# A change to a kernel

A Trainium2 kernel in raw Bass. Each change is traced through the code before it is run; then its result is given, and at the end why.

## The inputs

From the reference program:

~~~python
D_MODEL = 1024
BATCH = 1
SEQ = 512
DEPTH = 2
N_META = 16
MLA_HEADS = 8
Q_LORA = 384
KV_LORA = 256
QK_NOPE = 64
QK_ROPE = 32
V_HEAD = 64
ROPE_THETA = 10000.0
Q_BLOCK = 128
HG_HEADS = 4
HG_KDIM = 128
HG_VDIM = 128
HG_CHUNK = 64
D_FF = 2816
EPS = 1e-6
NEG_BIG = -1e30
F_MIN = 1e-20
MLA_WIDTH = MLA_HEADS * V_HEAD
HG_FWIDTH = HG_HEADS * HG_KDIM
HG_WIDTH = HG_HEADS * HG_VDIM
IN_SPLITS = (Q_LORA, KV_LORA, QK_ROPE, HG_FWIDTH, HG_FWIDTH, HG_WIDTH, HG_WIDTH, D_MODEL, D_MODEL)
D_IN = sum(IN_SPLITS)
DEPTH_2 = 1
SSM_WIDTH = D_MODEL // 2
SSM_GROUP = 16
SSM_GROUPS = SSM_WIDTH // SSM_GROUP
SSM_STATE = 64
N_HEADS = 8
HEAD_DIM = 64
ATTN_WIDTH = N_HEADS * HEAD_DIM
KV_DIM = HEAD_DIM
IDX_HEADS = 4
IDX_DIM = 64
INDEX_TOPK = 256
N_BRANCH = 2
D_FF_2 = -(-8 * D_MODEL // (3 * 256)) * 256
RMS_EPS = 1e-6
DT_MIN = 1e-3
DT_MAX = 1e-1
IN_SIZES = (SSM_WIDTH, ATTN_WIDTH, KV_DIM, KV_DIM, IDX_HEADS * IDX_DIM, IDX_DIM, IDX_HEADS, N_BRANCH * D_MODEL)
def setup_inputs(seed=0):
    out = dict(first_inputs(seed))
    for name, value in second_inputs(seed + 1).items():
        if name != "x":
            out[name + "_2"] = value
    return out
def setup_inputs(seed=0):
    import zlib
    import numpy as np
    out = dict(_drawn_inputs(seed))
    spreads = {}
    factors = {'ffn1_norm': 3.308,
     'mix_norm': 3.058,
     'q_norm': 8.0,
     'kv_norm': 8.0,
     'hg_lb_raw': 2.827,
     'hg_norm': 4.759,
     'ffn2_norm': 3.972,
     'norm1_g_2': 4.723,
     'A_re_2': 64.0,
     'A_im_2': 36.392,
     'log_dt_2': 36.976,
     'B_re_2': 51.296,
     'B_im_2': 51.168,
     'C_re_2': 51.352,
     'C_im_2': 51.816,
     'b_glu_2': 44.317,
     'q_norm_g_2': 8.0,
     'k_norm_g_2': 8.0,
     'idx_k_norm_g_2': 7.672,
     'norm2_g_2': 3.569}
    for name, (base, spread) in spreads.items():
        noise = np.random.default_rng([zlib.crc32(name.encode()), seed]).standard_normal(out[name].shape)
        drawn = base * np.exp(spread * noise) if base else spread * noise
        out[name] = __import__('jax').numpy.asarray(drawn.astype(out[name].dtype))
    for name, factor in factors.items():
        out[name] = (out[name] * factor).astype(out[name].dtype)
    return out
~~~

## The kernel

This version passes the check below. Parts that the changes do not touch are left out, as marked.

~~~python
from contextlib import ExitStack
import itertools
import numpy as np
import concourse.bass as bass
from concourse import mybir
F32 = mybir.dt.float32
F32R = mybir.dt.float32r
I32 = mybir.dt.int32
ALU = mybir.AluOpType
ACT = mybir.ActivationFunctionType
AX = mybir.AxisListType.X
P = 128
# ... lines 13 to 25 left out
FT = DFF // P
# ... lines 27 to 34 left out
PLAIN = 4
BLOCK = 4
W_PAIRS = FT - PLAIN
W_TAIL = FT - 4 * BLOCK
DOWNS = (2,) * 15 + (1, 1, 0)
assert len(DOWNS) == W_PAIRS and sum(DOWNS) == 4 * KD
W_KT = [KD] * (2 * PLAIN) + [x for nd in DOWNS for x in [KD, KD] + [BLOCK] * nd] + [W_TAIL] * KD
W_UNITS = len(W_KT)
W_FIRST = 2 * PLAIN
# ... lines 44 to 68 left out
SPL, PAIRS = 4, 2
# ... lines 70 to 100 left out
def build(nc, a, out):
    with ExitStack() as ctx:
        place = [16512]
        def at(name, shape, dt=F32, offset=None):
            n = int(np.prod(shape[1:])) * 4
            o = place[0] if offset is None else offset
            if offset is None:
# ... lines 108 to 152 left out
        SH = at("SH", [P, 4 * 512], F32R, orr + 16 * T1 * 4)
        SL = at("SL", [P, 4 * 512], F32R, orr + 16 * T1 * 4 + 8192)
# ... lines 155 to 163 left out
        pair = [ctx.enter_context(nc.psum_tensor(f"pair{i}", [P, 2, 512], F32)) for i in range(PAIRS)]
        aux = ctx.enter_context(nc.psum_tensor("aux", [P, 4, 512], F32))
        aux45, aux67 = aux[:, 0:2, :], aux[:, 2:4, :]
        sb = [pair[i][:, 1, :] for i in range(2)]
        bank = [aux45[:, 0, :], aux45[:, 1, :], aux67[:, 0, :], aux67[:, 1, :]]
# ... lines 169 to 171 left out
        S = {n: ctx.enter_context(nc.semaphore(n)) for n in ("apart warm s5v_in gate_sig gates_in split_hi split_done gemm_done evacuated norm_act x_ready ss_done rms_done rstd_ok "
                  "w_prod w_own w_p1 w_read w_gate w_up w_free w_sum w_hi w_lo w_x w_t w_thi w_tlo silu_done a_done ahi_done a_ready sig_done m_done mhi_done m_ready consts_in params_in "
# ... lines 174 to 182 left out
        def landed(l, k, i=0):
            return ((B2 // SPL + k // SPL if l is None else l * (LAYER // SPL) + k // SPL) + i + 1) * 16
        def U(l, k, i=0):
            return (B2 + k if l is None else l * LAYER + k) + i * 4
# ... lines 187 to 190 left out
        def psum_pair(k, th):
            if 2 * th == SEQ:
                return halves(pair[k % PAIRS][:, 0, :], th)
            return pair[k % PAIRS][:, :, 0:th]
        def tm(i, n=T1):
            return tmp[:, i * T1:i * T1 + n]
        GS, US, A32, SG, SQ, SQA = range(6)
        SQ2 = (SQ, GS)
        ROPED = (SQ, SQA, A32)
        HSQ, HRMS = (SQ, SQA, SG, US), GS
# ... lines 201 to 248 left out
        negq = [negr[:, 64 * i * (i + 1):64 * (i + 1) * (i + 2)] for i in range(4)]
        negm = [negt[:, 64 * i * (i + 1):64 * (i + 1) * (i + 2)] for i in range(4)]
        gates1 = gat[:, :].rearrange("p (m t) -> p m t", t=T1)
        gates2 = gat[:, 0:2 * KD * SEQ].rearrange("p (m t) -> p m t", t=SEQ)
        hgv = [gst[:, 0, :], gst[:, 1, :], negt[:, 0:T1], negt[:, T1:2 * T1]]
        HK4 = 512
        def wt32(th):
            return R[:, 8 * T1:8 * T1 + 16 * th].rearrange("p (n k t) -> p n k t", n=4, k=4)
        def wth(th):
            return TH[:, 0:16 * th].rearrange("p (n k t) -> p n k t", n=4, k=4)
# ... lines 259 to 264 stand in the diff
            k, m = W_FIRST + 4 * 12, 0
            for t in range(12, W_PAIRS):
                yield t, k, range(m, m + DOWNS[t])
                k, m = k + 2 + DOWNS[t], m + DOWNS[t]
        class Plan:
            def __init__(self, steps, slices, units):
                self.slices, self.units = slices, units
                self.tiles = [(k, kt, kk) for k, kt in units for kk in range(kt)]
                self.parts, self.done, at = [], [], 0
                for n in range(steps):
# ... lines 275 to 343 left out
        at1 = [Attn(TT1, f"mla{l}", (aux45, pair[1]), int(l == DEPTH - 1)) for l in range(DEPTH)]
# ... lines 345 to 355 left out
        block = ctx.enter_context(nc.Block())
        @block.sync
        def _(sp):
            def load(l, k, src, kt, i=0):
                sp.wait_ge(S["gemm_done"], U(l, k, i) + 1)
                apart(sp)
                sp.dma_start(raw[:, k % SPL, 0:kt * P].rearrange("p (k m) -> p k m", k=kt), src).then_inc(raw_loaded[k % SPL], 16)
            def cols(w, l, k0, kt, c0):
                if l is None:
# ... lines 365 to 368 left out
            def ffn(l, ub, gate, up, down, up0):
                f0, k = 0, ub
                for nf in SEGS:
                    with sp.Fori(0, nf // 2) as i:
                        for j in range(2):
                            f, kj = f0 + j, k + 2 * j
                            load(l, kj, cols(gate, l, 0, KD, f * P + i * (2 * P)), KD, i)
                            load(l, kj + 1, cols(up, l, 0, KD, up0 + f * P + i * (2 * P)), KD, i)
# ... lines 377 to 382 left out
            def ffn_w(l, ub, gate, up, down, up0, hold=False):
                for j in range(PLAIN):
                    load(l, ub + 2 * j, cols(gate, l, 0, KD, j * P), KD)
                    if hold and j == 0:
                        sp.wait_ge(h_in[3], 16)
                    load(l, ub + 2 * j + 1, cols(up, l, 0, KD, up0 + j * P), KD)
                for g in range(1, 4):
                    k = ub + W_FIRST + 16 * (g - 1)
                    with sp.Fori(0, 4) as i:
                        load(l, k, cols(up, l, 0, KD, up0 + BLOCK * g * P + i * P), KD, i)
                        load(l, k + 1, cols(gate, l, 0, KD, BLOCK * g * P + i * P), KD, i)
                        for j in range(2):
                            load(l, k + 2 + j, cols(down, l, BLOCK * (g - 1), BLOCK, j * P + i * (2 * P)), BLOCK, i)
                for t, k, ms in singles():
                    load(l, ub + k, cols(up, l, 0, KD, up0 + (PLAIN + t) * P), KD)
                    load(l, ub + k + 1, cols(gate, l, 0, KD, (PLAIN + t) * P), KD)
                    for j, m in enumerate(ms):
# ... lines 400 to 434 left out
        @block.gpsimd
        def _(pool):
            pool.sem_inc(S["gemm_done"], SPL)
            pool.sem_inc(S["evacuated"], PAIRS)
            pool.sem_inc(S["w_prod"], 5)
            pool.sem_inc(S["w_free"], 1)
            def split(l, k, kt, i=0, kp=None):
                kp = kt if kp is None else kp
                pool.wait_ge(S["split_hi"], U(l, k, i) + 1)
# ... lines 444 to 446 left out
                ins.then_inc(S["split_done"], 1)
# ... lines 448 to 451 left out
            def split_half(l, k, i):
                s = k % SPL
                pool.wait_ge(S["split_hi"], U(l, k, i) + 1)
                nc.gpsimd.tensor_tensor(wl[:, s, HK4:2 * HK4], raw[:, s, HK4:2 * HK4], wh[:, s, HK4:2 * HK4].bitcast(F32),
                                        ALU.subtract).then_inc(S["split_done"], 1)
            def turn(l, k, n, i, nd=2):
                pool.wait_ge(S["w_sum"], n * 2 + 2)
                split(l, k, KD, i)
                split_half(l, k + 1, i)
                for j in range(nd):
                    split(l, k + 2 + j, BLOCK, i)
            def ffn_w(l, ub, fs):
                for j in range(2 * PLAIN):
                    split(l, ub + j, KD)
                n0 = W_PAIRS * fs
                for g in range(1, 4):
                    with pool.Fori(0, 4) as i:
                        turn(l, ub + W_FIRST + 16 * (g - 1), n0 + 4 * (g - 1) + i, i)
                for t, k, ms in singles():
                    turn(l, ub + k, n0 + t, 0, len(ms))
# ... lines 472 to 549 left out
        @block.tensor
        def _(pe):
            def gemm(l, k, kt, xs, th, i=0, ready=None, t0=0, sums=None, part=None, alone=False):
                whole = part is None
                part = range(kt) if whole else part
                if part[0] == 0:
                    pe.wait_ge(S["split_hi"], U(l, k, i) + 1)
                    pe.wait_ge(S["evacuated"], U(l, k, i) + (PAIRS if alone else 1))
                s = k % SPL
                pp = pair[0 if alone else k % PAIRS]
                terms = ((wh, xs[0]), (wh, xs[1]), (wl, xs[0]))
                def term(kk, n):
                    w, x = terms[n]
                    if n == 2 and kk == 0:
                        pe.wait_ge(S["split_done"], U(l, k, i) + 1)
# ... lines 565 to 570 left out
                if whole and ready is None:
# ... lines 572 to 574 left out
                else:
                    for kk in part:
# ... lines 577 to 579 left out
                        if ready is not None:
                            pe.wait_ge(*ready(kk))
                        if sums is not None and kk == kt - 1:
# ... lines 583 to 586 left out
                if part[-1] == kt - 1:
                    mm.then_inc(S["gemm_done"], 1)
            def norm_sum(t, T, pa=aux45, sq=SQA):
                pe.wait_ge(S["consts_in"], 16)
                pe.wait_ge(S["x_ready"], t)
                for h in range(2):
                    mm = nc.tensor.matmul(pa[:, h, 0:T // 2], ones, tm(sq)[:, h * (T // 2):(h + 1) * (T // 2)],
                                          start=True, stop=True)
                mm.then_inc(S["ss_done"], 1)
            def norm_sum_2(pa, sq, last):
                for n, x in enumerate((sq, last)):
                    pe.wait_ge(*((S["sq_ok"], KD - 1), (S["sq_act"], KD))[n])
# ... lines 599 to 605 stand in the diff
                    return [lambda kk, w=w: w[:, at + kk * P:at + kk * P + P] for w in (hi, lo)]
                def tokens(k0, half):
                    return [lambda kk, x=x: x[:, k0 + kk, rows[half]] for x in (xh, xl)]
                def combined(m):
                    return [lambda kk, x=x: x[:, m, kk, :] for x in (wth(th), wtl(th))]
                def product(b, w, x, lo=None):
                    for t, (u, y) in enumerate(((w[0], x[0]), (w[0], x[1]), (w[1], x[0]))):
# ... lines 613 to 643 stand in the diff
                th = T // 2
                for j in range(2 * PLAIN):
                    gemm(l, ub + j, KD, (xh, xl), th,
                         ready=(lambda kk: (S["x_ready"], x0 + kk + 1)) if j == 0 else None,
                         sums=((norm_sum, (nrm, T)),) if j == 0 else None)
                n0 = W_PAIRS * fs
                def block(g):
                    o = tiles_of(g)
                    return (ah[:, o:o + BLOCK, :], al[:, o:o + BLOCK, :]), fi * FT + BLOCK * (g + 1)
                for g in range(1, 4):
# ... lines 654 to 660 stand in the diff
                        for kk in part:
                            if j == 0:
                                pe.wait_ge(S["a_ready"], fi * FT + 4 * BLOCK + kk + 1)
                            gemm(l, k + j, W_TAIL, (ah, al), th, part=(kk,))
                for j in range(2, KD):
                    gemm(l, k + j, W_TAIL, (ah, al), th)
            def ffn(l, ub, fi, x0, T, nrm):
                th = T // 2
                k, f0 = ub, 0
# ... lines 670 to 700 left out
            def attention(A, lhs_q, rhs_k, v_of, mask_of, between=None, after=None, tail=None):
                tt, sm = A.tt, A.sem
                ctr = {"r": 0}
                def scores(n):
# ... lines 705 to 712 left out
                    if h == 0 and A is at2:
# ... lines 714 to 716 left out
                    for b, c0, c1 in parts:
                        mm = nc.tensor.matmul(b[0:sz, 0:c1 - c0], lhs_q(h, st, sz), rhs_k(h, c0, c1), start=True, stop=mask_of(i, c0, c1)[2] is None)
                        m0, m1, msk = mask_of(i, c0, c1)
                        if msk is not None:
# ... lines 721 to 728 left out
                def turn(n):
                    i, h = A.at(n)
                    st, sz = tt[i]
                    pe.wait_ge(sm["p_done"], n + 1)
                    apart(pe)
                    round_free()
                    for x, c in enumerate(A.chunks[n]):
                        ks, kn = tt[c]
                        mm = nc.tensor.transpose(A.turned(n, x, kn, sz), pbuf[n % 2][0:sz, ks:ks + kn], ident[0:sz, 0:sz])
                    mm.then_inc(sm["pt_done"], 1)
                    if A.last(n):
                        nc.tensor.transpose(A.shared(n), pmeta[0:sz, 128 * (i % 2):128 * (i % 2) + 128], ident).then_inc(sm["mt_done"], 1)
# ... lines 741 to 745 left out
                def values(n):
# ... lines 747 to 753 left out
                    own = sorted(A.chunks[n])
                    for x in own:
                        ks, kn = tt[x]
                        mm = nc.tensor.matmul(bank[3][0:sz, h * 64:h * 64 + 64], ptbuf[n % 2][0:kn, x, 0:sz], v_of(x, kn, h),
                                              start=x == own[0] and (h == 0 or i == 0 or not A.meta), stop=x == i and (i == 0 or not A.meta))
# ... lines 759 to 769 left out
                for n in range(A.n):
                    if n + 1 < A.n:
                        scores(n + 1)
                    if between is not None:
                        between(n)
                    turn(n)
                    if after is not None:
                        after(n)
# ... lines 778 to 782 left out
                if tail is not None:
                    tail(0)
                turn_out(len(tt) - 1)
                if tail is not None:
                    tail(1)
            def v_turns(src, base, tiles=range(len(TT1)), free=None):
                for i in tiles:
# ... lines 790 to 793 left out
                    if i == 1 and free is not None:
# ... lines 795 to 798 left out
            for l in range(DEPTH):
# ... lines 800 to 811 left out
                def rotate(u, pa=aux45, src=SG):
                    pe.wait_ge(S["evacuated"], U(l, u) + 1 + PAIRS)
# ... lines 814 to 846 left out
                def first_gate(x):
                    if x == 0:
                        pe.wait_ge(S["evacuated"], U(l, U_GATE) + PAIRS)
                        gemm(l, U_GATE, KD, (xh, xl), T // 2, t0=t0)
                pe.wait_ge(S["evacuated"], U(l, U_HG) + PAIRS)
# ... lines 852 to 972 left out
            for j in range(13 + EARLY):
                gemm(None, U_IN2 + j, KD, (xh, xl), th,
                     ready=(lambda kk: (S["x_ready"], x2 - KD + kk + 1)) if j == 0 else None,
                     sums=((norm_sum_2, (aux45, SQA, SQ2[1])), (norm_sum_2, (aux67, A32, US))) if j == 0 else None)
                if j == KI + 1:
                    norm2(0)
                if j == VW + 1:
                    pe.wait_ge(S["evacuated"], U(None, U_IN2 + VW) + 1 + PAIRS)
# ... lines 981 to 997 left out
            pe.wait_ge(S["evacuated"], U(None, U_IN2 + 12) + 1 + PAIRS)
            def gate2(g, part=None):
                if part is None:
# ... lines 1001 to 1032 left out
            def more2(n, slot):
                for k, kt, kk in PLAN2.parts[n][slot]:
                    if k < U_GLU:
                        xs = (xh, xl)
                    elif k < U_PROJ2:
                        xs = (ah, al)
                        pe.wait_ge(S["gl_ready"], kk + 1)
                    else:
                        xs = (ah[:, 4:8, :], al[:, 4:8, :])
                        pe.wait_ge(S["yo_ready"], DEPTH * 8 + kk + 1)
                    gemm(None, k, kt, xs, th, part=(kk,))
# ... lines 1044 to 1051 left out
        @block.scalar
        def _(act):
# ... lines 1054 to 1058 left out
            def hi(l, k, i, n, n0=0):
                act.wait_ge(raw_loaded[k % SPL], landed(l, k, i))
                nc.scalar.activation(wh[:, k % SPL, n0:n], raw[:, k % SPL, n0:n], ACT.Copy).then_inc(S["split_hi"], 1)
            def ahead(l, k, i=0, turns=1):
                kts = KT2 if l is None else KT1[l] + W_KT[:AHEAD]
# ... lines 1064 to 1068 left out
            def prep(src, gain, hi, T, sq=SQ):
                nc.scalar.activation(tm(sq, T), src, ACT.Square)
                nc.scalar.activation(hi, src, ACT.Copy, scale=gain).then_inc(S["norm_act"], 1)
# ... lines 1072 to 1079 left out
            def w_his(n, x, done):
                act.wait_ge(S["w_sum"], n * 2 + x + 1)
                act.wait_ge(S["w_prod"], done)
                sl = slice(1024 * x, 1024 * x + 1024)
                nc.scalar.activation(SH[:, sl], ws32[x], ACT.Copy).then_inc(S["w_hi"], 1)
            def w_tile(fs, kk, T, own):
                if kk >= 2:
                    act.wait_ge(S["w_t"], 4 * fs + kk - 1)
                nc.scalar.activation(tm((SQ, SQA)[kk % 2], T), hT[:, kk, T1 - T:T1], ACT.Copy, scale=own(kk)).then_inc(S["w_x"], 1)
            def w_thi(fs, kk, th):
                act.wait_ge(S["w_t"], 4 * fs + kk + 1)
                nc.scalar.activation(wth(th)[:, :, kk, :], wt32(th)[:, :, kk, :], ACT.Copy).then_inc(S["w_thi"], 1)
            def activated(n, tile, T):
# ... lines 1093 to 1102 stand in the diff
                if after is None:
                    hi(l, q + 1, i, W_TAIL * P)
                    hi(l, q + 2, i, W_TAIL * P)
                else:
                    hi(l, q, i, KD * P)
                    hi(l, q + 1, i, KD * P, HK4)
                    w_his(n + 1, 0, n * 5 + 5 + 3)
                    w_his(n + 1, 1, n * 5 + 5 + 5)
                act.wait_ge(S["w_gate"], n + 1)
                nc.scalar.activation(tm(SG, T), tm(GS, T), ACT.Silu).then_inc(S["silu_done"], 1)
                activated(f, tile, T)
                if after is not None:
                    hi(l, q + 2, i, (BLOCK if after else W_TAIL) * P)
            def ffn_w(l, ub, fi, T, nrm, gain, last, fs, own):
                th, n0 = T // 2, W_PAIRS * fs
                w_tile(fs, 0, T, own)
                w_tile(fs, 1, T, own)
                for j in range(PLAIN):
                    act.wait_ge(S["evacuated"], U(l, ub + 2 * j) + 1 + PAIRS)
# ... lines 1122 to 1144 stand in the diff
                for g, nf in enumerate(SEGS):
                    def turn(i, turns, k=k, f0=f0):
                        for j in range(2):
                            act.wait_ge(S["evacuated"], U(l, k + 2 * j, i) + 1 + PAIRS)
                            nc.scalar.activation(tm(SG, T), tm(GS, T), ACT.Silu).then_inc(S["silu_done"], 1)
                            ahead(l, k + 2 * j, i, turns)
                            activated(fi * FT + f0 + j + i * 2, j + i * 2, T)
                            ahead(l, k + 2 * j + 1, i, turns)
                    peel = nf != KD
                    with act.Fori(0, nf // 2 - peel) as i:
                        turn(i, nf // 2 - peel)
                    if peel:
                        turn(nf // 2 - 1, 1)
# ... lines 1158 to 1166 left out
            def residual(l, ub, nrm, gain, T):
                for m in range(KD):
                    act.wait_ge(S["evacuated"], U(l, ub + m) + 1 + PAIRS)
# ... lines 1170 to 1172 left out
            def residual_twice(l, ub, nrm, gain, T):
                for m in range(KD):
                    act.wait_ge(S["evacuated"], U(l, ub + m) + 1 + PAIRS)
                    hm = hT[:, m, T1 - T:T1]
                    nc.scalar.activation(xh[:, m, 0:T], hm, ACT.Copy, scale=gain(m)).then_inc(S["norm_act"], 1)
# ... lines 1178 to 1183 left out
                nc.scalar.activation(halves(rstd2[:, :], T), aux45[:, :, 0:T // 2], ACT.Copy, scale=EPS).then_inc(S["f_var"], 1)
                rms(nrm, T, D, rstd)
            def store(l, ub, nrm, gain, T):
                for m in range(KD):
                    ahead(l, ub + m)
                    act.wait_ge(S["evacuated"], U(l, ub + m) + 1 + PAIRS)
                    act.dma_start(out[m * P:(m + 1) * P, :], hT[:, m, N_META:T1]).then_inc(S["stored"], 16)
            def gate(l, ub, g, T, sets):
                act.wait_ge(S["evacuated"], U(l, ub + g) + 1 + PAIRS)
                if l is None:
# ... lines 1194 to 1200 left out
            def gates_back(l, ub, T, dst, sets, m0):
                for x in range(2):
                    act.wait_ge(gate_stored[x], sets * (KD * 16) + (m0 + KD) // 2 * 16)
                act.wait_ge(S["gemm_done"], U(l, ub + 2 * KD) + SPL)
                act.dma_start(dst[:, m0:m0 + KD, :], gscr[m0:m0 + KD, :, 0:T].rearrange("m p t -> p m t")).then_inc(S["gates_in"], 16)
            def merged(l, ub, T, m0):
                for m in range(KD):
                    act.wait_ge(S["m_done"], m0 + m + 1)
                    nc.scalar.activation(mh[:, m, 0:T], tm(MB[m % 2], T), ACT.Copy).then_inc(S["mhi_done"], 1)
                    ahead(l, ub + m)
            def attention(A, between=None, scale=None):
                tt, sm = A.tt, A.sem
                for n in range(A.n):
# ... lines 1214 to 1228 left out
                    nc.scalar.activation(dst, src, ACT.Exp, bias=nmx[0:sz, n:n + 1], scale=1.0 if scale is None else scale[0:sz, n:n + 1],
                                         accum_out=rsum[0:sz, i % 2, h:h + 1]).then_inc(sm["p_done"], 1)
                    if between is not None:
# ... lines 1232 to 1248 left out
            for l in range(DEPTH):
# ... lines 1250 to 1252 left out
                for j in range(KQ + KKV):
                    act.wait_ge(S["evacuated"], U(l, U_C + j) + 1 + PAIRS)
# ... lines 1255 to 1258 left out
                for j in range(1 + 6 + 8):
                    ahead(l, U_C + 5 + j)
                    if j == 6:
                        act.wait_ge(S["rope_ready"], 3 * l + 1)
                        nc.scalar.activation(kT[64:96, :, :], tm(ROPED[0])[64:96, :].unsqueeze(1).broadcast_to([ROPE, HEADS, T1]),
                                             ACT.Copy).then_inc(S["rope_copied"], 1)
                    for n in (j - 10,) if j in (11, 12) else ():
                        act.wait_ge(S["rope_ready"], 3 * l + n + 1)
                        for x in range(4):
                            ins = nc.scalar.activation(qT[64:96, 4 * (n - 1) + x, :], tm(ROPED[n])[32 * x:32 * x + 32, :], ACT.Copy)
                        ins.then_inc(S["rope_copied"], 1)
                nc.scalar.activation(rsum[:, 1, 7:8], eps[:, 0:1], ACT.Exp)
                def hg_inputs(n):
# ... lines 1272 to 1274 left out
                    if n == PLANS[l].silu:
                        act.wait_ge(S["evacuated"], U(l, U_HG + 8) + PAIRS)
# ... lines 1277 to 1279 left out
                    if n == PLANS[l].sig:
                        act.wait_ge(S["evacuated"], U(l, U_HG + 12) + PAIRS)
# ... lines 1282 to 1285 left out
                for i, (st, sz) in enumerate(TT1):
                    act.wait_ge(S["vt_done"], l * 10 + 5 + i + 1)
                    nc.scalar.activation(vtok2[0:sz, i, :], bank[3 - i % 2][0:sz, :], ACT.Copy).then_inc(S["vt_copied"], 1)
                t0, T = real(l)
                lv = g = 0
                for i, (st, sz) in enumerate(TT1):
                    lv += sz.bit_length()
                    while g < 2 * KD - 1 and OUT_AT[g] < lv:
                        gate(l, U_GATE, g, T, l)
                        g += 1
                    if i == len(TT1) - 1:
# ... lines 1297 to 1299 left out
                        gate(l, U_GATE, g, T, l)
                        gates_back(l, U_GATE, T, gates, l, KD)
                    if i < len(TT1) - 1:
                        act.wait_ge(S["kht_done"], l * 4 + i + 1)
                        nc.scalar.activation(khT[0:sz, :, :], bank[3][0:sz, :].rearrange("p (h k) -> p h k", h=HG),
                                             ACT.Copy).then_inc(S["kht_copied"], 1)
                        act.wait_ge(at1[l].sem["pt_copied"], at1[l].n + at1[l].groups)
                        nc.scalar.activation(oh[:, i, t0:T1], oT[:, i, t0:T1], ACT.Copy).then_inc(S["oth"], 1)
                    act.wait_ge(S["o_done"], l * 5 + i + 1)
                    nc.scalar.activation(HQ[:, :, st:st + sz], bank[2].rearrange("p (h t) -> p h t", h=HG)[:, :, 0:sz],
                                         ACT.Copy, scale=128 ** -0.5).then_inc(S["o_evac"], 1)
# ... lines 1311 to 1319 left out
                for h in range(HG):
                    act.wait_ge(S["yb_in"], l * HG + h + 1)
                    nc.scalar.activation(ah[:, 4 + h, :], tm((A32, SQ)[h % 2]), ACT.Copy).then_inc(S["ybhi"], 1)
# ... lines 1323 to 1349 left out
            def gates(g0, g1):
                for g in range(g0, g1):
                    gate(None, U_GATE2, g, SEQ, DEPTH)
# ... lines 1353 to 1362 left out
            def permute(j):
                if j >= 1:
                    act.wait_ge(S["u_out"], 16 * j)
                nc.scalar.activation(tm(SG, SEQ).rearrange("p (j c) -> p j c", j=CH), uT[:, j, :].rearrange("p (c j) -> p j c", j=CH),
                                     ACT.Copy).then_inc(S["u_perm"], 1)
# ... lines 1368 to 1375 left out
            def rows_of_chunk(b):
                act.wait_ge(S["wt_done"], b + 1)
                for x in range(2):
                    ins = nc.scalar.activation(WT[:, 4 * x:4 * x + 4, :], sb[x].rearrange("p (g r) -> p g r", g=4), ACT.Copy)
                ins.then_inc(S["wt_copied"], 1)
            def responses(b):
# ... lines 1382 to 1384 left out
                for x in range(2):
                    ins = nc.scalar.activation(MK[:, 4 * x:4 * x + 4, :], sb[x][0:PCH, :].rearrange("p (g r) -> p g r", g=4), ACT.Copy)
# ... lines 1387 to 1397 left out
            for j in range(13):
                if j in (KI, K2) or j >= U0:
                    act.wait_ge(S["evacuated"], U(None, U_IN2 + j) + 1 + PAIRS)
# ... lines 1401 to 1432 left out
            for b in range(4):
# ... lines 1434 to 1439 left out
                nc.scalar.activation(ybuf[:, :], bank[3], ACT.Copy).then_inc(S["y_sb"], 1)
# ... lines 1441 to 1447 left out
            def s5_out(n):
                if n == 27:
                    act.wait_ge(at2.sem["pt_copied"], 29)
                    nc.scalar.activation(ah[:, 0:4, 0:384], oT[:, :, 0:384], ACT.Copy).then_inc(S["oth"], 2)
# ... lines 1452 to 1462 left out
                if n == GELU_AT:
                    for j in range(4):
# ... lines 1465 to 1467 left out
                        nc.scalar.activation(ah[:, j, 0:SEQ], uT[:, j, :], ACT.Copy).then_inc(S["gl_act"], 1)
                if n == GLU_AT:
                    for x in range(2):
                        act.wait_ge(gate_stored[x], (DEPTH * KD + KD) * 16)
                    act.wait_ge(S["gemm_done"], U(None, U_GLU) + SPL)
                    act.dma_start(gates2, gscr[:, :, 0:SEQ].rearrange("m p t -> p m t")).then_inc(S["gates_in"], 16)
                j = n - GLU_AT - 1
                if 0 <= j < 4:
                    act.wait_ge(S["evacuated"], U(None, U_GLU + j) + 1 + PAIRS)
# ... lines 1477 to 1479 left out
                if 0 <= j < 4:
                    act.wait_ge(S["gl_in"], 4 + j + 1)
                    nc.scalar.activation(ah[:, 4 + j, 0:SEQ], glu[j], ACT.Copy, scale=0.5).then_inc(S["gl_hi"], 1)
# ... lines 1483 to 1487 left out
            nc.scalar.activation(ah[:, 0:4, 384:SEQ], oT[:, :, 384:SEQ], ACT.Copy).then_inc(S["oth"], 2)
# ... lines 1489 to 1494 left out
        @block.vector
        def _(dve):
            step = Seq(dve, S["dve_step"])
            v = nc.vector
            def evac(l, k, dst, scale, th, i=0, alone=False, units=1):
                dve.wait_ge(S["gemm_done"], U(l, k, i) + 1 + SPL)
                v.tensor_tensor(halves(dst, th), psum_pair(0 if alone else k, th), halves(scale, th), ALU.mult).then_inc(S["evacuated"], units)
            def evac_tanh(k, dst, gate):
                dve.wait_ge(S["gemm_done"], U(None, k) + 1 + SPL)
                v.scalar_tensor_tensor(dst, gate, 1.0, psum_pair(k, SEQ // 2).rearrange("p a t -> p (a t)"), ALU.add, ALU.mult).then_inc(S["evacuated"], 1)
            def prep(t, src, gain, hi, lo, T, first, sq=SQ):
                dve.wait_ge(S["norm_act"], t + 1)
                if first:
                    v.tensor_copy(tm(SQA, T), tm(sq, T))
                else:
                    v.tensor_tensor(tm(SQA, T), tm(SQA, T), tm(sq, T), ALU.add)
                return v.scalar_tensor_tensor(lo, src, gain, hi.bitcast(F32), ALU.mult, ALU.subtract).then_inc(S["x_ready"], 1)
            def inv_rms(n, T, dst, count=None):
                dve.wait_ge(S["rms_done"], n + 1)
                v.reciprocal(dst[:, 0:T], dst[:, 0:T]).then_inc(S["rstd_ok"], 1)
                dve.wait_ge(S["rstd_ok"], n + 1 if count is None else count)
            def add_residual(l, k, m, factor, T, i=0, units=1):
                dve.wait_ge(S["gemm_done"], U(l, k, i) + 1 + SPL)
                hm = hT[:, m, T1 - T:T1] if isinstance(m, int) else hT[:, bass.ds(m, 1), T1 - T:T1].rearrange("p o t -> p (o t)")
                v.scalar_tensor_tensor(halves(hm, T // 2), psum_pair(k, T // 2), factor, halves(hm, T // 2),
                                       ALU.mult, ALU.add).then_inc(S["evacuated"], units)
# ... lines 1521 to 1525 left out
            def residual_twice(l, ub, factor, t0, gain, T):
                def tile(m):
# ... lines 1528 to 1534 left out
                    for dst, sq in ((SQA, SQ2[m % 2]), (A32, (SG, US)[m % 2])):
# ... lines 1536 to 1545 left out
            def w_sums(l, k, n, i):
                s, s1 = k % SPL, (k + 1) % SPL
                a11, a12, a21, a22 = raw[:, s, 0:HK4], raw[:, s, HK4:2 * HK4], raw[:, s1, 0:HK4], raw[:, s1, HK4:2 * HK4]
                s1_, s2_, s3_, s4_ = (ws32[x // 2][:, x % 2 * HK4:(x % 2 + 1) * HK4] for x in range(4))
# ... lines 1550 to 1557 left out
            def w_sums_lo(n, x):
# ... lines 1559 to 1561 left out
                v.tensor_tensor(SL[:, sl], ws32[x], SH[:, sl].bitcast(F32), ALU.subtract).then_inc(S["w_lo"], 1)
            def w_tokens(fs, kk, T, own):
                th = T // 2
                x = tm((SQ, SQA)[kk % 2], T)
                b12, b21, b22 = x[:, th:T], hT[:, kk + 4, T1 - T:T1 - th], hT[:, kk + 4, T1 - th:T1]
                t1, t2, t3, t4 = (wt32(th)[:, n, kk, :] for n in range(4))
                dve.wait_ge(S["w_x"], 4 * fs + kk + 1)
                step(v.tensor_tensor(t1, b12, x[:, 0:th], ALU.subtract))
                step(v.scalar_tensor_tensor(t2, b22, own(kk + 4), t1, ALU.mult, ALU.subtract))
                v.scalar_tensor_tensor(t3, b22, own(kk + 4), b12, ALU.mult, ALU.subtract)
                v.scalar_tensor_tensor(t4, b21, own(kk + 4), t2, ALU.mult, ALU.subtract).then_inc(S["w_t"], 1)
            def w_tlo(fs, kk, th):
                dve.wait_ge(S["w_thi"], 4 * fs + kk + 1)
                v.tensor_tensor(wtl(th)[:, :, kk, :], wt32(th)[:, :, kk, :], wth(th)[:, :, kk, :].bitcast(F32), ALU.subtract).then_inc(S["w_tlo"], 1)
# ... lines 1576 to 1583 left out
            def turn(l, k, n, i, T, factor, f, tile, ms, following):
                th = T // 2
                last = 1 if following is None else 3
                p1, u2, u3, u4 = tm(SQA)[:, 0:th], tm(GS)[:, th:T], tm(SQ)[:, th:T], tm(SQ)[:, 0:th]
                u2_c11 = tmp[:, th:2 * T1 - th].rearrange("p (a t) -> p a t", a=2)[:, :, 0:th]
                def twice(x):
                    return x.unsqueeze(1).broadcast_to([P, 2, th])
                dve.wait_ge(S["w_p1"], n + 1)
                dve.wait_ge(S["gemm_done"], U(l, k, i) + 1 + SPL)
                dve.wait_ge(S["w_prod"], n * 5 + 5 + 2)
                v.tensor_tensor(u2_c11, aux[:, 1:3, 0:th], twice(p1), ALU.add).then_inc(S["w_read"], 1)
                if len(ms):
                    add_residual(l, k + 2, ms[0], factor, T, i, 1 if len(ms) > 1 else last)
                if following is not None:
                    w_sums(l, following, n + 1, i)
                dve.wait_ge(S["w_prod"], n * 5 + 5 + 4)
                dve.wait_ge(S["w_read"], n * 2 + 1)
                v.tensor_tensor(halves(tm(SQ, T), th), aux[:, 1:3, 0:th], twice(u2), ALU.add).then_inc(S["w_read"], 1)
                dve.wait_ge(S["gemm_done"], U(l, k + 1, i) + 1 + SPL)
                dve.wait_ge(S["w_read"], n * 2 + 2)
                v.tensor_tensor(halves(tm(GS, T), th), aux[:, 0:2, 0:th], twice(u3), ALU.add).then_inc(S["w_up"], 1)
                dve.wait_ge(S["w_up"], n * 2 + 1)
                v.tensor_tensor(tm(GS, T), tm(GS, T), rstd[:, 0:T], ALU.mult).then_inc(S["w_gate"], 1)
                dve.wait_ge(S["w_prod"], n * 5 + 5 + 5)
                v.tensor_tensor(tm(US)[:, th:T], aux[:, 3, 0:th], u4, ALU.add).then_inc(S["w_free"], 1)
                dve.wait_ge(S["w_free"], n + 2)
                v.tensor_tensor(tm(US, T), tm(US, T), rstd[:, 0:T], ALU.mult).then_inc(S["w_up"], 1)
                dve.wait_ge(S["w_up"], n * 2 + 2)
                a_mult(f, T)
                if following is not None:
                    w_sums_lo(n + 1, 0)
                if len(ms) > 1:
                    add_residual(l, k + 3, ms[1], factor, T, i, last)
                a_lo(f, tile, T)
                if following is not None:
                    w_sums_lo(n + 1, 1)
            def ffn_w(l, ub, fi, T, factor, last, fs, own):
                th, n0 = T // 2, W_PAIRS * fs
# ... lines 1622 to 1633 stand in the diff
                    a_mult(fi * FT + j, T)
                    if j == PLAIN - 1:
                        w_sums_lo(n0, 1)
# ... lines 1637 to 1643 stand in the diff
                        k = ub + W_FIRST + 16 * (g - 1)
                        turn(l, k, n0 + 4 * (g - 1) + i, i, T, factor, fi * FT + BLOCK * g + i, tiles_of(g) + i, (i * 2, i * 2 + 1), k + 4)
                for t, k, ms in singles():
                    turn(l, ub + k, n0 + t, 0, T, factor, fi * FT + PLAIN + t, (PLAIN + t) % (2 * BLOCK), ms,
                         ub + k + 2 + len(ms) if t + 1 < W_PAIRS else None)
                last(ub + W_END)
            def ffn(l, ub, fi, T, factor, last, hook):
                k, f0, th = ub, 0, T // 2
                apart(dve)
                for g, nf in enumerate(SEGS):
                    with dve.Fori(0, nf // 2) as i:
                        for j in range(2):
# ... lines 1656 to 1658 left out
                            dve.wait_ge(S["evacuated"], U(l, kj + 1, i) + 1 + PAIRS)
# ... lines 1660 to 1670 left out
            def gate(l, ub, g, T, sets, scale):
# ... lines 1672 to 1674 left out
            def gated(l, k, m, gates, T):
                if l is None:
                    return evac_tanh(k, gates[:, m, :], gates[:, m, :])
                evac(l, k, gates[:, m, :], gates[:, m, :], T // 2)
            def merged(l, ub, gates, T, m0):
# ... lines 1680 to 1682 left out
                for m in range(KD):
# ... lines 1684 to 1686 left out
                    if l is None:
# ... lines 1688 to 1690 left out
                    dve.wait_ge(S["evacuated"], U(l, ub + m) + 1 + PAIRS)
# ... lines 1692 to 1695 left out
            def attention(A, out_to, between=None, before=None, scale=None, tail=None):
                tt, sm = A.tt, A.sem
                ctr = {"r": 0}
                def row_max(n):
# ... lines 1700 to 1705 left out
                    if scale is not None:
# ... lines 1707 to 1739 left out
                for n in range(A.n):
                    if n + 1 < A.n:
                        row_max(n + 1)
                    if before is not None:
                        before(n)
                    copies(n)
                    if between is not None:
# ... lines 1747 to 1752 left out
                if tail is not None:
# ... lines 1754 to 1783 left out
            for l in range(DEPTH):
# ... lines 1785 to 1809 left out
                for j in range(4):
                    dve.wait_ge(S["gemm_done"], U(l, U_UQ + j) + 1 + SPL)
                    v.tensor_tensor(halves(qT[0:64, 2 * j, :], th), psum_pair(U_UQ + j, th)[0:64], halves(rstd_q[0:64, :], th), ALU.mult)
                    v.tensor_tensor(halves(qT[0:64, 2 * j + 1, :], th), psum_pair(U_UQ + j, th)[64:128], halves(rstd_q[64:128, :], th),
                                    ALU.mult).then_inc(S["evacuated"], 1)
# ... lines 1815 to 1824 left out
                for j in range(4):
                    k = U_UKV + 2 * j
                    dve.wait_ge(S["gemm_done"], U(l, k) + 1 + SPL)
                    v.tensor_tensor(halves(kT[0:64, 2 * j, :], th), psum_pair(k, th)[0:64], halves(rstd_kv[0:64, :], th), ALU.mult)
                    v.tensor_tensor(halves(kT[0:64, 2 * j + 1, :], th), psum_pair(k, th)[64:128], halves(rstd_kv[64:128, :], th),
                                    ALU.mult).then_inc(S["evacuated"], 1)
# ... lines 1831 to 1865 left out
                def due(lv):
                    if lv in OUT_AT:
                        gate(l, U_GATE, OUT_AT.index(lv), T, l, rstd[:, t0:T1])
# ... lines 1869 to 2038 left out
            assert next(pieces, None) is None
# ... lines 2040 to 2056 left out
            def gates(g0, g1):
                for g in range(g0, g1):
                    gate(None, U_GATE2, g, SEQ, DEPTH, rstd2[:, :])
# ... lines 2060 to 2147 left out
            def more2(n, slot):
                for q in PLAN2.ends(n, slot):
# ... lines 2150 to 2152 left out
                    elif k < U_PROJ2:
                        dve.wait_ge(S["gemm_done"], U(None, k) + 1 + SPL)
                        v.tensor_copy(halves(glu[k - U_GLU], th), psum_pair(k, th)).then_inc(S["evacuated"], 1)
# ... lines 2156 to 2274 left out
~~~

## The check

Each version is built for the chip and then run in the instruction-level simulator with its race detector on. The run must end, and the outputs must be finite and agree with the reference within bounds. A version can fail by a data race, a semaphore race, a deadlock, NaN or inf, wrong values, a read of memory that it has not written, or a refusal by the build. The simulator fills memory that was never written with NaN and refuses most reads of bytes that still belong to an earlier tile.

## Change 1, to the kernel above

~~~diff
--- before.py
+++ after.py
@@ -259,6 +259,10 @@
         def wtl(th):
             return TL[:, 0:16 * th].rearrange("p (n k t) -> p n k t", n=4, k=4)
         ws32 = (gst[:, :, :].rearrange("p a t -> p (a t)")[:, 0:1024], negt[:, 0:1024])
+        def own_bank(t):
+            return t > 0 and DOWNS[t - 1] < 2
+        def first_bank(own):
+            return pair[0][:, 0, :] if own else aux[:, 3, :]
         def tiles_of(g):
             return BLOCK * (g % 2)
         def singles():
@@ -599,7 +603,7 @@
                     for h in range(2):
                         mm = nc.tensor.matmul(pa[:, h, 0:th], ones, tm(x)[:, h * th:(h + 1) * th], start=(n == 0), stop=(n == 1))
                 mm.then_inc(S["ss_done"], 1)
-            def turn(l, k, n, i, fs, th, xs, a0, nd=2):
+            def turn(l, k, n, i, fs, th, xs, a0, nd=2, own=False):
                 s, s1 = k % SPL, (k + 1) % SPL
                 rows = (slice(0, th), slice(th, 2 * th))
                 def weights(hi, lo, at):
@@ -613,31 +617,38 @@
                         if t == 2 and lo is not None:
                             pe.wait_ge(*lo)
                         for kk in range(4):
-                            mm = nc.tensor.matmul(aux[:, b, 0:th], u(kk), y(kk), start=t == 0 and kk == 0, stop=t == 2 and kk == 3)
+                            mm = nc.tensor.matmul(b[:, 0:th], u(kk), y(kk), start=t == 0 and kk == 0, stop=t == 2 and kk == 3)
                     return mm
                 up, gate = (wh[:, s, :], wl[:, s, :]), (wh[:, s1, :], wl[:, s1, :])
                 pe.wait_ge(S["split_hi"], U(l, k, i) + 1)
-                pe.wait_ge(S["w_free"], n + 1)
-                product(3, weights(*up, 0), tokens(0, 0), (S["split_done"], U(l, k, i) + 1)).then_inc(S["w_prod"], 1)
-                product(2, weights(*up, HK4), tokens(4, 0)).then_inc(S["gemm_done"], 1)
+                if own:
+                    pe.wait_ge(S["evacuated"], U(l, k - 1) + 1 + PAIRS)
+                else:
+                    pe.wait_ge(S["w_free"], n + 1)
+                product(first_bank(own), weights(*up, 0), tokens(0, 0), (S["split_done"], U(l, k, i) + 1)).then_inc(S["w_prod"], 1)
+                if own:
+                    pe.wait_ge(S["w_up"], n * 2 - 1)
+                product(aux[:, 2, :], weights(*up, HK4), tokens(4, 0)).then_inc(S["gemm_done"], 1)
                 pe.wait_ge(S["w_tlo"], 4 * fs + 4)
                 def gate_product():
                     pe.wait_ge(S["split_hi"], U(l, k + 1, i) + 1)
-                    product(0, weights(*gate, HK4), combined(3), (S["split_done"], U(l, k + 1, i) + 1)).then_inc(S["gemm_done"], 1)
+                    product(aux[:, 0, :], weights(*gate, HK4), combined(3), (S["split_done"], U(l, k + 1, i) + 1)).then_inc(S["gemm_done"], 1)
                 if nd:
                     gate_product()
                 pe.wait_ge(S["w_hi"], n * 2 + 1)
-                product(1, weights(SH, SL, 512), combined(1), (S["w_lo"], n * 2 + 1)).then_inc(S["w_prod"], 1)
+                product(aux[:, 1, :], weights(SH, SL, 512), combined(1), (S["w_lo"], n * 2 + 1)).then_inc(S["w_prod"], 1)
                 if nd:
                     gemm(l, k + 2, BLOCK, xs, th, i, ready=lambda kk: (S["a_ready"], a0))
                 else:
                     gate_product()
                 pe.wait_ge(S["w_read"], n * 2 + 1)
-                product(1, weights(SH, SL, 0), combined(0)).then_inc(S["w_prod"], 1)
+                product(aux[:, 1, :], weights(SH, SL, 0), combined(0)).then_inc(S["w_prod"], 1)
                 pe.wait_ge(S["w_hi"], n * 2 + 2)
-                product(2, weights(SH, SL, 1024), combined(2), (S["w_lo"], n * 2 + 2)).then_inc(S["w_prod"], 1)
+                product(aux[:, 2, :], weights(SH, SL, 1024), combined(2), (S["w_lo"], n * 2 + 2)).then_inc(S["w_prod"], 1)
                 pe.wait_ge(S["w_p1"], n + 1)
-                product(3, weights(SH, SL, 1536), tokens(4, 1)).then_inc(S["w_prod"], 1)
+                if own:
+                    pe.wait_ge(S["w_free"], n + 1)
+                product(aux[:, 3, :], weights(SH, SL, 1536), tokens(4, 1)).then_inc(S["w_prod"], 1)
                 if nd > 1:
                     gemm(l, k + 3, BLOCK, xs, th, i)
             def ffn_w(l, ub, fi, x0, T, nrm, fs):
@@ -654,7 +665,7 @@
                     with pe.Fori(0, 4) as i:
                         turn(l, ub + W_FIRST + 16 * (g - 1), n0 + 4 * (g - 1) + i, i, fs, th, *block(g - 1))
                 for t, k, ms in singles():
-                    turn(l, ub + k, n0 + t, 0, fs, th, *block(3), len(ms))
+                    turn(l, ub + k, n0 + t, 0, fs, th, *block(3), len(ms), own_bank(t))
                 k = ub + W_END
                 for part in (range(W_TAIL - 1), (W_TAIL - 1,)):
                     for j in range(2):
@@ -1093,10 +1104,12 @@
                 act.wait_ge(S["a_done"], n + 1)
                 nc.scalar.activation(ah[:, bass.ds(tile, 1), 0:T].rearrange("p o t -> p (o t)"), tm(A32, T),
                                      ACT.Copy).then_inc(S["ahi_done"], 1)
-            def turn(l, k, n, i, T, f, tile, nd=2, after=2):
+            def turn(l, k, n, i, T, f, tile, nd=2, after=2, own=False):
                 th = T // 2
+                if own:
+                    act.wait_ge(S["w_read"], n * 2 - 1)
                 act.wait_ge(S["w_prod"], n * 5 + 5 + 1)
-                nc.scalar.activation(tm(SQA)[:, 0:th], aux[:, 3, 0:th], ACT.Copy).then_inc(S["w_p1"], 1)
+                nc.scalar.activation(tm(SQA)[:, 0:th], first_bank(own)[:, 0:th], ACT.Copy).then_inc(S["w_p1"], 1)
                 if nd > 1:
                     hi(l, k + 3, i, BLOCK * P)
                 q = k + 2 + nd
@@ -1122,23 +1135,23 @@
                     nc.scalar.activation(tm(SG, T), tm(GS, T), ACT.Silu).then_inc(S["silu_done"], 1)
                     q = 2 * j + AHEAD
                     hi(l, ub + q, 0, W_KT[q] * P, HK4 if q == W_FIRST + 1 else 0)
-                    if j == PLAIN - 1:
-                        w_thi(fs, j, th)
-                        w_his(n0, 0, n0 * 5 + 5)
-                        w_his(n0, 1, n0 * 5 + 5)
                     activated(fi * FT + j, j, T)
                     hi(l, ub + q + 1, 0, W_KT[q + 1] * P)
                     if j < PLAIN - 1:
                         w_thi(fs, j, th)
                     if j < 2:
                         w_tile(fs, j + 2, T, own)
+                    if j == 2:
+                        w_thi(fs, 3, th)
+                        w_his(n0, 0, n0 * 5 + 5)
+                        w_his(n0, 1, n0 * 5 + 5)
                 for g in range(1, 4):
                     with act.Fori(0, 4) as i:
                         k = ub + W_FIRST + 16 * (g - 1)
                         turn(l, k, n0 + 4 * (g - 1) + i, i, T, fi * FT + BLOCK * g + i, tiles_of(g) + i)
                 for t, k, ms in singles():
                     turn(l, ub + k, n0 + t, 0, T, fi * FT + PLAIN + t, (PLAIN + t) % (2 * BLOCK), len(ms),
-                         DOWNS[t + 1] if t + 1 < W_PAIRS else None)
+                         DOWNS[t + 1] if t + 1 < W_PAIRS else None, own_bank(t))
                 last(l, ub + W_END, nrm, gain, T)
             def ffn(l, ub, fi, T, nrm, gain, last, hook):
                 k, f0 = ub, 0
@@ -1622,12 +1635,11 @@
                 apart(dve)
                 for j in range(PLAIN):
                     evac(l, ub + 2 * j, tm(GS, T), rstd[:, 0:T], th)
-                    if j >= 1:
+                    if j in (1, 2):
                         w_tlo(fs, j - 1, th)
                     if j == 1:
                         w_tokens(fs, 1, T, own)
                     if j == PLAIN - 1:
-                        w_tlo(fs, j, th)
                         w_sums_lo(n0, 0)
                     evac(l, ub + 2 * j + 1, tm(US, T), rstd[:, 0:T], th, units=3 if j == PLAIN - 1 else 1)
                     dve.wait_ge(S["evacuated"], U(l, ub + 2 * j + 1) + 1 + PAIRS)
@@ -1637,7 +1649,9 @@
                     a_lo(fi * FT + j, j, T)
                     if j < PLAIN - 1:
                         w_tokens(fs, (0, 2, 3)[j], T, own)
-                    if j == PLAIN - 2:
+                    if j == 2:
+                        w_tlo(fs, 2, th)
+                        w_tlo(fs, 3, th)
                         w_sums(l, ub + W_FIRST, n0, 0)
                 for g in range(1, 4):
                     with dve.Fori(0, 4) as i:
~~~

### Trace

1. Hunks in order.
- Hunk 1 adds `own_bank(t)` and `first_bank(own)`: `pair[0]` bank 0 or `aux` bank 3.
- Hunks 2 and 3 (PE `turn`): `product` takes a bank AP. For `own`, the first wait becomes `evacuated`, `w_up` is awaited before bank 2, and `w_free` before bank 3.
- Hunk 4 passes `own_bank(t)` on PE.
- Hunk 5 (ACT `turn`): a wait on `w_read`, and p1 read from `first_bank(own)` into SQA.
- Hunk 6 (ACT `ffn_w`): `w_thi(3)` and both `w_his` move from the middle of j=3 to the end of j=2. The flag is passed too.
- Hunks 7 and 8 (DVE): `w_tlo(2)` and `w_tlo(3)` move from j=3 to the end of j=2, before `w_sums`.

2. Which turns are own? `DOWNS[t - 1] < 2` with fifteen 2s, then 1, 1, 0, gives t=16 and t=17 only. `singles()` starts at k=56: t=12 at 56, 13 at 60, 14 at 64, 15 at 68 (one down, unit 70), 16 at 71 (down 73), 17 at 74 (no down), and the tail at 76. The Fori turns keep the default False. PE and ACT use the same function, so they name the same bank.

3. Is `pair[0]` bank 0 free when t=16 writes p1? The wait is `U(l, k - 1) + 1 + PAIRS`, which for unit 70 is 73 relative to ub and layer. Before unit 70 is evacuated the count is 72. `add_residual(l, k + 2, ms[0], factor, T, i, ... last)` has `last` = 3, so the count jumps to 75. That increment comes from the read of unit 70 completing, and all earlier evacuations lie before it. Both pairs are therefore empty, whatever the parity.

4. Does something overwrite p1 before ACT reads it? In t=16, `gemm(l, k + 2, BLOCK, ...)` runs before the `w_p1` wait and goes to `pair[(ub + 73) % 2]`. With ub even this is `pair[1]`; with ub odd it would be `pair[0]`, and ACT's read would be unprotected. The definitions of ub are left out. Printed counts: `W_UNITS` = 8 + 36 + 32 + 8 = 84. After FFN1 the attention part has 5 + (1 + 6 + 8) = 20 units, HG appears as four groups of four, the gates number 2*KD = 16, and the merged units run in steps of KD. Every visible group sum is even, and `landed` requires LAYER to be a multiple of 4. The evidence favours even, so unit 73 is in `pair[1]`. That gemm's wait, `evacuated` >= 74, is met by 75, and `pair[1]`'s last unit 67 was evacuated before 70.

5. t=17: the wait is unit 73's evacuation, 76. The count goes from 75 to 78, because `following` is set at t=16. p1 again overwrites `pair[0]` bank 0, whose t=16 copy ACT has read: PE passed `pe.wait_ge(S["w_p1"], n + 1)` in t=16. At the tail, unit 76 takes `pair[0]` after PE passed t=17's `w_p1` wait. Unit 77 needs 78, which is present. Closed by the `w_p1` wait.

6. Bank 2 is now written without `w_free`. The new wait is `w_up` >= 2n-1. Each DVE turn increments `w_up` twice, so turn n-1's first increment makes it 2(n-1)+1 = 2n-1. That increment sits on the read of `aux[:, 0:2, 0:th]`, after DVE waited `w_read` >= 2(n-1)+2, so the second read of banks 1 and 2 has completed. Banks 0, 1 and 2 have no further reader in turn n-1. The one remaining aux read is `aux[:, 3, 0:th]`, in another bank, so no PSUM collision arises by the Trainium skill's bank rule ("PSUM — Partial Sum Buffer").

7. Bank 3 in an own turn: the final product waits `w_free` >= n+1. The initial 1 plus one per turn gives n+1 after turn n-1's read. ACT's p1 read of bank 3 in t=15 was awaited through `w_p1` there. Ordered.

8. SQA[0:th]: ACT may now copy p1 of turn n before `w_free`. The old p1's only reader is DVE's `v.tensor_tensor(u2_c11, aux[:, 1:3, 0:th], twice(p1), ...)`, which makes `w_read` 2(n-1)+1 = 2n-1. ACT waits for exactly that. The destination u2_c11 covers GS[th:T] and US[0:th], not SQA. u3 and u4 lie in SQ.

9. Can these waits form a cycle? PE at t=16 waits on DVE's turn 15 residual and first `w_up`. These need gemm_done for 68, 69 and 70, and w_prod up to the fourth product of turn 15, all issued by PE before turn 16. At t=17 the same holds with 71 to 73. ACT's `w_read` wait needs only DVE's previous turn. DVE's `w_sums` for the next turn needs raw slots released by earlier units: units 71 and 72 need gemm_done of 67 and 68, and units 74 and 75 need 70 and 71. No cycle. The w_prod order is still five per turn, so thresholds 5n+5+x name the same products.

10. Operands: ACT reads fp32 PSUM from `pair[0]`, and TensorE writes it with th at most 264 columns, inside one bank. p1's group starts with start=True, and no other group is open in that bank. Both are legal.

11. Plain phase on DVE: w_tokens run 0 (end of j=0), 1 (in j=1), 2 (end of j=1), 3 (end of j=2). w_tlo runs 0 in j=1, 1 in j=2, then 2 and 3 at the end of j=2: four in order, none lost. `w_tlo(2)` needs `w_thi` 4fs+3, and `w_tlo(3)` needs 4fs+4.

12. ACT at j=2: silu, `hi`, `activated(2)`, `hi`, `w_thi(2)`, `w_thi(3)`, `w_his` 0 and 1. `w_thi(3)` needs `w_t` = 4fs+4, made by tokens(3), which DVE issues before both w_tlo. tokens(3) needs `w_x` 4fs+4, from `w_tile(3)` at ACT j=1. `w_his` needs w_sum, made by `w_sums` after w_tlo(3). So the chain is tokens(3), thi(3), tlo(3), w_sums, w_his, with no backward edge.

13. Can hi or w_sums stall there? The test `q == W_FIRST + 1` with q = 2j + AHEAD implies an odd AHEAD, evidently 3, so j=2 splits units 7 and 8. Unit 8's raw needs unit 4 done, and w_sums' unit 9 needs unit 5 done. Both precede the evacuation of unit 5, which DVE performs earlier in j=2. PE can run 6 and 7, since their hi parts are issued before ACT blocks. The waits inside w_sums are left out, but its place among the units is unchanged.

14. SH is written a step earlier. `w_his(n0, ..., n0 * 5 + 5)` still waits for every earlier product, so old SH readers are finished. Other aliases in that region are left out; their phase precedes the FFN's units, and PE's earlier work is finished by unit 5. TensorE reads TH and TL only in turns, after `w_tlo` >= 4fs+4. `w_sums_lo(n0, 0)` at j=3 finds w_hi already made. The wt32 input of tlo(3) is ordered by w_t, then w_thi, so no same-engine read-after-write is open.

15. Weighing: no fault was found. The riskiest access is p1 in `pair[0]` bank 0, freed by the `evacuated` wait on unit k-1 and protected by `w_p1`. Its one unprinted support is an even ub, which the visible unit counts favour. The forecast is a pass.

Verdict before the run: it passes the check (chance of passing: 85 in 100).

### Result

The version failed with a data race.

~~~text
PsumBankConflict: PSUM bank conflict (core 0): PE WRITE(pair0) and the earlier Activation READ(pair0) both use PSUM bank 0, partitions 0-31, and nothing orders them: the earlier instruction is Activation instruction #1806 and engine PE is only synchronized with Activation instructions through #1805.
Prior Instruction I-25168 : ACT Activation wait:S[w_prod]>=356 out=[dt.float32@tmp_63_set+2640:[[3168, 128], [1, 256]]] in=[dt.float32@pair0_set:[[1024, 128], [1, 256]], 0, 1, 0] func=ActivationFunctionType.Copy  update:S[w_p1]++1
Current Instruction I-21433 :  PE Matmult wait:S[a_ready]>=104 out=[dt.float32@pair0_set:[[1024, 128], [1, 512]]] in=[dt.float32r@ah_56_set+2112:[[4224, 128], [1, 512]], dt.float32r@wh_55_set+2048:[[4096, 128], [1, 128]]] start_tensor_calc=True stop_tensor_calc=False tile_size=(128, 128) tile_position=(0, 0) 
~~~

## Trying a fix

Step 4 named this overwrite but wrongly judged `ub` even. The earlier instruction waits `w_prod` >= 356 = 5n+6, so n = 70, or 54 + 16: ACT's p1 copy for t=16 with `fs` = 3. The current matmul waits `a_ready` >= 104 = 4*22 + 16, reads `ah` tile 2112/528 = 4 and `wh` slot 2048/1024 = 2. It is the gemm of `k + 2`, unit ub+73; slot 2 gives ub % 4 = 1, so it goes to `pair[0]`. PE issues it before `w_p1`, which orders p1's read. The fixed `pair[0]` in `first_bank` set this off. p1 needs the pair that this gemm leaves alone, `pair[(k + 1) % 2]`, on both engines. Choosing it by `k` keeps every wait; an earlier `w_p1` wait would hold the gemm back.

~~~diff
--- before.py
+++ after.py
@@ -262,6 +262,6 @@
         def own_bank(t):
             return t > 0 and DOWNS[t - 1] < 2
-        def first_bank(own):
-            return pair[0][:, 0, :] if own else aux[:, 3, :]
+        def first_bank(own, k):
+            return pair[(k + 1) % PAIRS][:, 0, :] if own else aux[:, 3, :]
         def tiles_of(g):
             return BLOCK * (g % 2)
@@ -626,5 +626,5 @@
                 else:
                     pe.wait_ge(S["w_free"], n + 1)
-                product(first_bank(own), weights(*up, 0), tokens(0, 0), (S["split_done"], U(l, k, i) + 1)).then_inc(S["w_prod"], 1)
+                product(first_bank(own, k), weights(*up, 0), tokens(0, 0), (S["split_done"], U(l, k, i) + 1)).then_inc(S["w_prod"], 1)
                 if own:
                     pe.wait_ge(S["w_up"], n * 2 - 1)
@@ -1110,5 +1110,5 @@
                     act.wait_ge(S["w_read"], n * 2 - 1)
                 act.wait_ge(S["w_prod"], n * 5 + 5 + 1)
-                nc.scalar.activation(tm(SQA)[:, 0:th], first_bank(own)[:, 0:th], ACT.Copy).then_inc(S["w_p1"], 1)
+                nc.scalar.activation(tm(SQA)[:, 0:th], first_bank(own, k)[:, 0:th], ACT.Copy).then_inc(S["w_p1"], 1)
                 if nd > 1:
                     hi(l, k + 3, i, BLOCK * P)
~~~

At t=16 the gemm of `k + 2` uses `pair[k % 2]` and p1 the other pair, for either parity of `ub`. The chosen pair last held unit `k - 1`, whose evacuation PE already awaits. At t=17 p1 likewise replaces the evacuated unit 73, and units 76 and 77 follow the `w_p1` wait. No wait or count changes, so no deadlock is added. A fault after n = 70, hidden by this stop, is the remaining risk. Chance of passing: 91 in 100.

The patched version passed the check.

The run confirms that no reported conflict remains with p1 in the pair opposite the `k + 2` gemm, in both own turns, though it was not run on a chip. The patch cures the fault: the separate bank is kept, no wait is added and no overlap is given up. The three edits are one choice made on both engines, and none was run alone. The printed lines show no other place to mend.

## Why change 1 failed

The deciding rule is that accesses by two engines to one PSUM bank and quadrant must be ordered against each other, whatever addresses they touch. Here ACT's read must come first, because it needs p1 and the gemm overwrites it. The rule comes from the Trainium skill's page "PSUM — Partial Sum Buffer" and from the message. Before the change p1 lay in `aux` bank 3, which the `k + 2` gemm never writes. A chip could be harmed: a TensorE write meeting a ScalarE read there raises `PSUM_COLLISION` with wrong data, and the overwrite could also destroy p1.

The trace in hindsight. Step 4 found the exact hazard, "with ub odd it would be `pair[0]`, and ACT's read would be unprotected", and then dismissed it with "The evidence favours even". It counted only units of the `DEPTH` layers. It left out the second block, where `l` is None and `k` is numbered separately. There `range(13 + EARLY)` and `U_IN2 + 12` point to 13 input units, an odd group, so step 4's "Every visible group sum is even" is false, and this should have cast doubt on the parity; the start of that block's FFN itself is left out. The a_ready count, which gives fi = 4, makes that block the likely site. The mismatch is visible in the printed lines: `gemm` chooses its pair from `k % PAIRS`, while `first_bank` in the failing version ignored `k`.

Step 4's unit 67 in `pair[1]` and step 5's tail unit 76 in `pair[0]` are likewise false for odd ub. Unit 76 then takes `pair[1]` and unit 77 takes `pair[0]`, still after the `w_p1` wait. Step 15 rested the pass on the same guess. Step 3's claim that both pairs are empty holds for either parity, so at t=16 the patched version can use the pair of unit `k - 1` without a new wait.

To carry over. When a change borrows a fixed bank from a rotation indexed by unit number, take the index's parity at every caller, including separately numbered blocks, and check each gemm issued between the borrowed write and the wait on its reader.
